# A change to a kernel

A Trainium2 kernel in Tile for eight cores. Each change is traced through the code before it is run; then its result is given, and at the end why.

## The reference

~~~python
import jax, jax.numpy as jnp
from jax import lax
import numpy as np
D_MODEL = 4096
BATCH = 1
SEQ = 256
DEPTH = 1
MEM_LEN = 256
HEAD_DIM = 128
DIL_GROUPS = ((128, 1), (512, 4), (2048, 16))
ATTN_WIDTH = 3 * D_MODEL // 8
CONV_WIDTH = 3 * D_MODEL // 8
XATTN_WIDTH = D_MODEL // 4
MIX_WIDTH = ATTN_WIDTH + CONV_WIDTH + XATTN_WIDTH
N_ATTN_HEADS = ATTN_WIDTH // HEAD_DIM
HEADS_PER_DIL = N_ATTN_HEADS // len(DIL_GROUPS)
N_XATTN_HEADS = 4
XATTN_HEAD_DIM = XATTN_WIDTH // N_XATTN_HEADS
CONV_K = 3
IN_COLS = 4 * ATTN_WIDTH + 4 * CONV_WIDTH + 2 * XATTN_WIDTH
BLOCK = 128
ROPE_THETA = 10000.0
EPS = 1e-6
NEG_INF = -1e30
kernel_name = "hybrid_dilated_conv_memory_layer"
def rms_norm(x, g):
    x32 = x.astype(jnp.float32)
    y = x32 * lax.rsqrt(jnp.mean(x32 * x32, axis=-1, keepdims=True) + EPS)
    return (y * g.astype(jnp.float32)).astype(x.dtype)
def rope(x, pos):
    half = x.shape[-1] // 2
    inv = 1.0 / (ROPE_THETA ** (jnp.arange(half, dtype=jnp.float32) / half))
    ang = pos.astype(jnp.float32)[:, None] * inv[None, :]
    cos = jnp.cos(ang)[:, None, :]
    sin = jnp.sin(ang)[:, None, :]
    x32 = x.astype(jnp.float32)
    x1, x2 = x32[..., :half], x32[..., half:]
    return jnp.concatenate([x1 * cos - x2 * sin, x2 * cos + x1 * sin], axis=-1).astype(x.dtype)
def dilated_window_attention(q, k, v, window, dilation):
    b, s, h, dh = q.shape
    steps = window // dilation
    L = s // dilation
    nb = -(-L // BLOCK)
    Lp = nb * BLOCK
    bd = b * dilation
    def to_sub(t):
        t = t.reshape(b, L, dilation, h, dh).transpose(0, 2, 1, 3, 4).reshape(bd, L, h, dh)
        return jnp.pad(t, ((0, 0), (0, Lp - L), (0, 0), (0, 0)))
    def band(t):
        tp = jnp.pad(t, ((0, 0), (BLOCK, 0), (0, 0), (0, 0))).reshape(bd, nb + 1, BLOCK, h, dh)
        return jnp.concatenate([tp[:, :-1], tp[:, 1:]], axis=2)
    qb = to_sub(q).reshape(bd, nb, BLOCK, h, dh)
    kb = band(to_sub(k))
    vb = band(to_sub(v))
    scores = jnp.einsum('znqhd,znkhd->znhqk', qb, kb,
                        preferred_element_type=jnp.float32) * (dh ** -0.5)
    qi = jnp.arange(BLOCK)[:, None]
    kk = jnp.arange(2 * BLOCK)[None, :]
    dist = qi + BLOCK - kk
    key_pos = (jnp.arange(nb)[:, None, None] - 1) * BLOCK + kk[None]
    valid = (dist >= 0) & (dist <= steps) & (key_pos >= 0)
    scores = jnp.where(valid[None, :, None], scores, NEG_INF)
    lse = jax.nn.logsumexp(scores, axis=-1)
    p = jnp.exp(scores - lse[..., None])
    out = jnp.einsum('znhqk,znkhd->znqhd', p.astype(v.dtype), vb)
    out = out.reshape(b, dilation, Lp, h, dh)[:, :, :L].transpose(0, 2, 1, 3, 4).reshape(b, s, h, dh)
    lse = lse.transpose(0, 1, 3, 2).reshape(b, dilation, Lp, h)[:, :, :L]
    lse = lse.transpose(0, 2, 1, 3).reshape(b, s, h)
    return out, lse
def short_conv(u, w):
    s = u.shape[1]
    up = jnp.pad(u, ((0, 0), (CONV_K - 1, 0), (0, 0)))
    y = up[:, 0:s] * w[0]
    for j in range(1, CONV_K):
        y = y + up[:, j:j + s] * w[j]
    return y
def memory_cross_attention(q, mk, mv):
    scores = jnp.einsum('bshd,bmhd->bhsm', q, mk,
                        preferred_element_type=jnp.float32) * (q.shape[-1] ** -0.5)
    p = jax.nn.softmax(scores, axis=-1)
    return jnp.einsum('bhsm,bmhd->bshd', p.astype(mv.dtype), mv)
def setup_float32(seed: int = 0) -> dict:
    key = jax.random.key(0)
    ks = jax.random.split(key, 10)
    f32 = jnp.float32
    x = jax.random.normal(ks[0], (BATCH, SEQ, D_MODEL), f32)
    mem = jax.random.normal(ks[1], (BATCH, MEM_LEN, D_MODEL), f32)
    pre_norm = 1.0 + 0.05 * jax.random.normal(ks[2], (DEPTH, D_MODEL), f32)
    w_in = jax.random.normal(ks[3], (DEPTH, D_MODEL, IN_COLS), f32) * D_MODEL ** -0.5
    conv_w = jax.random.normal(ks[4], (DEPTH, CONV_K, CONV_WIDTH), f32) * CONV_K ** -0.5
    mem_norm = 1.0 + 0.05 * jax.random.normal(ks[5], (DEPTH, D_MODEL), f32)
    w_mem_kv = jax.random.normal(ks[6], (DEPTH, D_MODEL, 2 * XATTN_WIDTH), f32) * D_MODEL ** -0.5
    w_out = jax.random.normal(ks[7], (DEPTH, MIX_WIDTH, D_MODEL), f32) * MIX_WIDTH ** -0.5
    post_norm = 1.0 + 0.05 * jax.random.normal(ks[8], (DEPTH, D_MODEL), f32)
    return {"x": x, "mem": mem, "pre_norm": pre_norm, "w_in": w_in, "conv_w": conv_w,
            "mem_norm": mem_norm, "w_mem_kv": w_mem_kv, "w_out": w_out,
            "post_norm": post_norm}
def reference_float32(x, mem, pre_norm, w_in, conv_w, mem_norm, w_mem_kv, w_out, post_norm):
    b, s, _ = x.shape
    m_len = mem.shape[1]
    pos = jnp.arange(s)
    mem_pos = jnp.arange(m_len)
    sizes = (ATTN_WIDTH,) * 4 + (CONV_WIDTH,) * 4 + (XATTN_WIDTH,) * 2
    split_pts = [int(c) for c in np.cumsum(sizes)[:-1]]
    for layer in range(DEPTH):
        h = rms_norm(x, pre_norm[layer])
        proj = h @ w_in[layer]
        q_a, k_a, v_a, z_a, u_c, b_c, c_c, z_c, q_x, z_x = jnp.split(proj, split_pts, axis=-1)
        q_a = rope(q_a.reshape(b, s, N_ATTN_HEADS, HEAD_DIM), pos)
        k_a = rope(k_a.reshape(b, s, N_ATTN_HEADS, HEAD_DIM), pos)
        v_a = v_a.reshape(b, s, N_ATTN_HEADS, HEAD_DIM)
        outs, lses = [], []
        for g, (window, dil) in enumerate(DIL_GROUPS):
            sl = slice(g * HEADS_PER_DIL, (g + 1) * HEADS_PER_DIL)
            o, l = dilated_window_attention(q_a[:, :, sl], k_a[:, :, sl], v_a[:, :, sl], window, dil)
            outs.append(o)
            lses.append(l)
        o = jnp.stack(outs, axis=2)
        alpha = jax.nn.softmax(jnp.stack(lses, axis=2), axis=2)
        y_attn = (o * alpha[..., None].astype(o.dtype)).reshape(b, s, ATTN_WIDTH)
        y_attn = y_attn * jax.nn.silu(z_a)
        y_conv = b_c * short_conv(c_c * u_c, conv_w[layer]) * jax.nn.silu(z_c)
        mkv = rms_norm(mem, mem_norm[layer]) @ w_mem_kv[layer]
        mk, mv = jnp.split(mkv, 2, axis=-1)
        mk = rope(mk.reshape(b, m_len, N_XATTN_HEADS, XATTN_HEAD_DIM), mem_pos)
        mv = mv.reshape(b, m_len, N_XATTN_HEADS, XATTN_HEAD_DIM)
        qx = rope(q_x.reshape(b, s, N_XATTN_HEADS, XATTN_HEAD_DIM), pos + m_len)
        y_x = memory_cross_attention(qx, mk, mv).reshape(b, s, XATTN_WIDTH) * jax.nn.silu(z_x)
        y = jnp.concatenate([y_attn, y_conv, y_x], axis=-1) @ w_out[layer]
        x = x + rms_norm(y, post_norm[layer])
    return x
_drawn_inputs = setup_float32
def setup_float32(seed=0):
    import zlib
    import numpy as np
    out = dict(_drawn_inputs(seed))
    spreads = {}
    factors = {'mem_norm': 8.0}
    for name, (base, spread) in spreads.items():
        noise = np.random.default_rng([zlib.crc32(name.encode()), seed]).standard_normal(out[name].shape)
        drawn = base * np.exp(spread * noise) if base else spread * noise
        out[name] = __import__('jax').numpy.asarray(drawn.astype(out[name].dtype))
    for name, factor in factors.items():
        out[name] = (out[name] * factor).astype(out[name].dtype)
    return out
def setup_inputs():
    return {k: jnp.asarray(v).astype(jnp.bfloat16) for k, v in setup_float32(0).items()}
def reference(**inputs):
    out = reference_float32(**{k: v.astype(jnp.float32) for k, v in inputs.items()})
    return jax.tree.map(lambda v: v.astype(jnp.bfloat16), out)
~~~

## The kernel

This version passes the check below. Parts that the changes do not touch are left out, as marked.

~~~python
from contextlib import ExitStack
import ml_dtypes
import numpy as np
import concourse.bass as bass
from concourse import mybir
from concourse.libnrt import (
    PhysicalAddress,
    get_dma_mask_from_physical,
    logical_to_physical_core_id,
# ... lines 10 to 15 stand in the diff
POOL = mybir.EngineType.Pool
EPS = 1e-6
D = 4096
S = 256
KT = 32
def input_shard_spec():
    chip = ("core_a", "core_b", "hbm")
    return {
        "w_out": (None, None, chip),
        "post_norm": (None, chip),
        "mem": (None, None, chip),
        "mem_norm": (None, chip),
    }
def _rope_tables():
    def cs(half, pos):
        inv = 1.0 / (10000.0 ** (np.arange(half, dtype=np.float64) / half))
        ang = inv[:, None] * np.asarray(pos, np.float64)[None, :]
        return np.cos(ang), np.sin(ang)
    pos = np.arange(S)
    c, s = cs(64, pos)
    ca = np.concatenate([c, c], 0)
    sa = np.concatenate([-s, s], 0)
    cx, sx = cs(128, pos + S)
    cm, sm = cs(128, pos)
    one, zero = np.ones((128, S)), np.zeros((128, S))
    per_m = [
        np.stack([ca, sa, cx, sx, one, zero]),
        np.stack([ca, sa, cx, sx, one, zero]),
# ... lines 44 to 50 stand in the diff
    for h in range(2):
        i = np.arange(128)[:, None] + 128 * h
        for g, dil in enumerate((1, 4, 16)):
            d = i - j
            ok = (d >= 0) & (d % dil == 0) & (d // dil <= 128)
            out[h, :, g, :] = np.where(ok, 0.0, -1e30)
    return out.reshape(2, 128, 3 * S)
def _arm_targets(arm):
    node = arm.node_id_4
    r = arm.logical % 8
    chip = arm.logical - r
    got = {}
    for q in range(4):
        ph = logical_to_physical_core_id(chip + r - r % 4 + q, node, trn_type="TRN2")
        got[q] = (
            PhysicalAddress.from_phys(ph),
            get_dma_mask_from_physical(int(arm) % 128, ph),
        )
    return r, got
def _split_engines(masks, counts):
    taken, got = 0, []
    for mask, n in zip(masks, counts):
        free = [e for e in range(16) if mask >> e & 1 and not taken >> e & 1][:n]
        assert len(free) == n, (masks, counts)
        m = sum(1 << e for e in free)
        taken |= m
        got.append(m)
    return got
def kernel(tc, ins, outs):
    nc = tc.nc
    x = ins["x"][0]
    mem = ins["mem"][0]
    w_in = ins["w_in"][0]
    w_mkv = ins["w_mem_kv"][0]
    w_out = ins["w_out"][0]
    conv_w = ins["conv_w"][0]
    pre = ins["pre_norm"]
    memn = ins["mem_norm"]
    post = ins["post_norm"]
    out = outs[0][0]
    groups = [list(range(8))]
    rope_d = nc.inline_tensor(_rope_tables(), name="rope_tabs")
    mask_d = nc.inline_tensor(_masks().astype(ml_dtypes.bfloat16), name="mask_tabs")
# ... lines 94 to 102 stand in the diff
        big = es.enter_context(tc.sbuf_pool(name="big", bufs=1))
        work = es.enter_context(tc.sbuf_pool(name="work", bufs=2))
        one = es.enter_context(tc.sbuf_pool(name="one", bufs=1))
        psum = es.enter_context(tc.psum_pool(name="ps", bufs=6))
        psum_t = es.enter_context(tc.psum_pool(name="pst", bufs=2))
        can1 = one.tile([128, 2816], BF, name="can1")
# ... lines 109 to 135 stand in the diff
        m_v = mem.rearrange("(t p) d -> p t d", p=128)
        wa = w_in[:, 0:6144].rearrange("(kt p) (m g s c) -> p kt m g s c", p=128, m=4, g=3, s=2)
        wx = w_in[:, 12288:14336].rearrange("(kt p) (q s b c) -> p kt q s b c", p=128, q=2, s=2, b=2)
        wm = w_mkv.rearrange("(kt p) (q s b c) -> p kt q s b c", p=128, q=2, s=2, b=2)
        wc = w_in[:, 6144:12288].rearrange("(kt p) (s c) -> p kt s c", p=128, s=4)
        wo = w_out.rearrange("(kt p) c -> p kt c", p=128)
# ... lines 142 to 147 stand in the diff
        for c in range(8):
# ... lines 149 to 155 stand in the diff
            for g in range(3):
                nc.sync.dma_start(
                    out=w[:, :, g * 256 : (g + 1) * 256],
                    in_=wa[:, ks, bass.ds(m_s, 1), g, bass.ds(s_s, 1), :].rearrange(
                        "p k o i d -> p k (o i d)"
                    ),
                )
            nc.sync.dma_start(
                out=w[:, :, 768:1024],
                in_=wx[
                    :, ks, bass.ds(mq_s, 1), bass.ds(s_s, 1), bass.ds(h_s, 1), :
# ... lines 167 to 177 stand in the diff
        w2 = []
        for c in range(2):
            w = wpool.tile([128, 16, 256], BF, name="w")
            nc.sync.dma_start(
                out=w[:],
                in_=wm[
                    :, 16 * c : 16 * c + 16, bass.ds(1 - mq_s, 1), bass.ds(s_s, 1),
                    bass.ds(h_s, 1), :,
                ].rearrange("p k o i b d -> p k (o i b d)"),
            )
            w2.append(w)
        w3 = []
# ... lines 190 to 206 stand in the diff
                nc.sync.dma_start(out=w[:], in_=wo[:, 0:8, :])
            elif c == 1:
                nc.sync.dma_start(out=w[:, 0:4], in_=wo[:, 8:12, :])
# ... lines 210 to 223 stand in the diff
            tp = psum_t.tile([128, 4, S], BF, name="tp")
            for k in range(4):
                for t in range(2):
                    col = c0 + k * 128
                    nc.tensor.transpose(
                        tp[:, k, t * 128 : (t + 1) * 128], src[:, t, col : col + 128], ident[:]
                    )
            nc.vector.tensor_tensor(
                out=dst, in0=tp[:], in1=g.unsqueeze(2).to_broadcast([128, 4, S]), op=ALU.mult
            )
        acc1 = [psum.tile([128, 2, S], F32, name="acc") for _ in range(4)]
        for c in range(8):
            transpose_in(xn, c * 512, xT[:, 4 * c : 4 * c + 4, :], gT[:, 4 * c : 4 * c + 4])
            for k in range(4):
                kk = 4 * c + k
                for u in range(8):
                    nc.tensor.matmul(
                        acc1[u // 2][:, u % 2, :],
                        lhsT=w1[c][:, k, u * 128 : (u + 1) * 128],
                        rhs=xT[:, kk, :],
                        start=(kk == 0 and u % 2 == 0),
# ... lines 245 to 251 stand in the diff
                )
                ms = one.tile([128, 2], F32, name="ms")
                for t in range(2):
                    junk = one.tile([128, 1024], BF, name="junk")
                    nc.scalar.activation(
                        junk[:, 0:512], mn[:, t, :], ACTF.Square, accum_out=ms[:, t : t + 1]
                    )
                nc.vector.tensor_copy(mmsg[:, 1024:1026], ms[:])
                nc.vector.tensor_tensor(
                    out=mmsg[:, 1026:1028], in0=ms[:], in1=mmsg[:, 1024:1026], op=ALU.subtract
                )
                inc = cc.remote_dma_broadcast_einops(
                    mTall[:], mmsg[:], remote_sem=cc.sems[0], repeat="R p s -> S p R s"
                )
                cc.wait_inc(cc.sems[0], inc, acquire=[mTall[:]])
        def rstd_bcast(ss, nm):
            v = one.tile([128, 2], F32, name=nm + "v")
            nc.vector.tensor_scalar(v[:], ss[:], 1.0 / D, EPS, op0=ALU.mult, op1=ALU.add)
            nc.scalar.activation(v[:], v[:], ACTF.Sqrt)
            r = one.tile([128, 2], F32, name=nm + "r")
            nc.vector.reciprocal(r[:], v[:])
            bps = psum_t.tile([128, S], F32, name="tp")
            for t in range(2):
                rb = one.tile([128, 128], F32, name="rb")
                nc.vector.tensor_copy(rb[:], r[:, t : t + 1].to_broadcast([128, 128]))
                nc.tensor.matmul(
                    bps[:, t * 128 : (t + 1) * 128], lhsT=rb[:], rhs=identf[:],
                    start=True, stop=True,
                )
            rbc = one.tile([128, S], F32, name=nm + "rbc")
            nc.vector.tensor_copy(rbc[:], bps[:])
            return rbc
        xsp = one.tile([128, 2, 4], F32, name="xsp")
        for c in range(4):
            for t in range(2):
                junk = one.tile([128, 1024], BF, name="junk")
                nc.scalar.activation(
                    junk[:], xn[:, t, c * 1024 : (c + 1) * 1024], ACTF.Square,
                    accum_out=xsp[:, t, c : c + 1],
                )
        xss = one.tile([128, 2], F32, name="xss")
# ... lines 293 to 301 stand in the diff
            return ap.rearrange("p (t s) -> p t s", t=2)
        def acc(u):
            return acc1[u // 2][:, u % 2, :]
        for u in range(6):
            g, a = divmod(u, 2)
            t1 = work.tile([128, S], F32, name="t1")
            t2 = work.tile([128, S], F32, name="t2")
            nc.vector.tensor_tensor(out=t1[:], in0=acc(u), in1=tab[:, 0, :], op=ALU.mult)
            nc.vector.tensor_tensor(
                out=t2[0:64, :], in0=acc(u)[64:128, :], in1=tab[0:64, 1, :], op=ALU.mult
            )
            nc.vector.tensor_tensor(
                out=t2[64:128, :], in0=acc(u)[0:64, :], in1=tab[64:128, 1, :], op=ALU.mult
            )
            nc.gpsimd.tensor_tensor(out=mR[:, a, :, g, :], in0=th(t1[:]), in1=th(t2[:]), op=ALU.add)
        def rope_pair(a0, a1, cos, sin, outs_):
            for o, (p, q, op) in enumerate(((a0, a1, ALU.subtract), (a1, a0, ALU.add))):
                t1 = work.tile([128, S], F32, name="t1")
                t2 = work.tile([128, S], F32, name="t2")
                nc.vector.tensor_tensor(out=t1[:], in0=p, in1=cos, op=ALU.mult)
                nc.vector.tensor_tensor(out=t2[:], in0=q, in1=sin, op=ALU.mult)
                nc.gpsimd.tensor_tensor(out=outs_[o], in0=th(t1[:]), in1=th(t2[:]), op=op)
        rope_pair(
            acc(6), acc(7), tab[:, 2, :], tab[:, 3, :], [mX[:, :, 0, :], mX[:, :, 1, :]]
        )
        def group_exchange(dst_tile, moves, recv):
            for arm in tc.SwitchCoreId([POOL], n=256):
                r, tgt = _arm_targets(arm)
                lst = moves(r % 4)
                ms = _split_engines([tgt[q][1] for q, *_ in lst], [n for *_, n in lst])
                cc.remote_dma_fused(
                    [
                        bass.RemoteDMATransfer(
                            dma_engine_mask=m,
                            srcs=[s_],
                            dsts=[
                                bass.Dst(
                                    d_, rid=tgt[q][0].rid, pnc=tgt[q][0].pnc, write_sem=recv.sem
                                )
                            ],
                            alu_op=bass.HOSTGEN_ALU_COPY,
                        )
                        for (q, d_, s_, _), m in zip(lst, ms)
                    ]
                )
            cc.wait_inc(recv, 16, acquire=[dst_tile[:]])
        cQ, cK, cV = can1[:, 0:384], can1[:, 384:1152], can1[:, 1152:1920]
        cZ, cQX, cZX = can1[:, 1920:2304], can1[:, 2304:2560], can1[:, 2560:2816]
        def f2(ap):
            return ap.rearrange("p a b -> p (a b)")
        def f3(ap):
            return ap.rearrange("p a b c -> p (a b c)")
        def moves1(m):
            lst = []
            for q in range(4):
                a, h = divmod(q, 2)
                if m in (1, 2):
                    lst.append((q, cK if m == 1 else cV, f3(mR[:, a]), 3))
                else:
                    lst.append((q, cQ if m == 0 else cZ, f2(mR[:, a, h]), 3))
            for h in range(2):
                lst.append((2 * (m % 2) + h, cQX if m < 2 else cZX, f2(mX[:, h]), 2))
            return lst
        group_exchange(can1, moves1, cc.sems[1])
        mss = one.tile([128, 2], F32, name="mss")
        nc.vector.tensor_reduce(
            mss[:],
            mTall[:, :, 1024:1028].rearrange("p r (a t) -> p t r a", t=2),
            axis=AX.XY,
            op=ALU.add,
# ... lines 372 to 378 stand in the diff
                nc.tensor.matmul(
                    acc2[:, u, :],
                    lhsT=w2[kk // 16][:, kk % 16, u * 128 : (u + 1) * 128],
                    rhs=mTall[:, kk // 4, (kk % 4) * S : (kk % 4 + 1) * S],
                    start=(kk == 0 and u == 0),
                    stop=(kk == KT - 1),
                    skip_group_check=True,
                )
        mM = one.tile([128, 2, 2, 128], BF, name="mM", tag="mn")
        rope_pair(
            acc2[:, 0, :], acc2[:, 1, :], tab[:, 4, :], tab[:, 5, :],
            [mM[:, :, 0, :], mM[:, :, 1, :]],
        )
        def moves2(m):
            d_ = f3(can2[:, 1 - m // 2])
            return [(2 * (m % 2) + h, d_, f3(mM[:]), 8) for h in range(2)]
        group_exchange(can2, moves2, cc.sems[2])
        yS = one.tile([128, 3, 128], BF, name="yS")
        yX = one.tile([128, 2, 128], BF, name="yX")
        q3 = cQ.rearrange("p (g s) -> p g s", g=3)
        k4 = cK.rearrange("p (t g s) -> p t g s", t=2, g=3)
        v4 = cV.rearrange("p (t g s) -> p t g s", t=2, g=3)
        sc = one.tile([128, 3, S], F32, name="sc")
        sps0 = psum.tile([128, 2, S], F32, name="acc")
        sps1 = psum.tile([128, 2, S], F32, name="acc")
        sps = [sps0[:, 0, :], sps0[:, 1, :], sps1[:, 0, :]]
        for g in range(3):
            for t in range(2):
                nc.tensor.matmul(
                    sps[g][:, t * 128 : (t + 1) * 128], lhsT=q3[:, g, :], rhs=k4[:, t, g, :],
                    start=True, stop=True, skip_group_check=True,
                )
        mask3 = mask[:].rearrange("p (g s) -> p g s", g=3)
        for g in range(3):
            nc.vector.scalar_tensor_tensor(
                out=sc[:, g, :], in0=sps[g], scalar=128.0**-0.5, in1=mask3[:, g, :],
                op0=ALU.mult, op1=ALU.add,
            )
        def softmax(sc_ap, n, scale, nm):
            nmx = one.tile([128, 1], F32, name=nm + "nmx")
            nc.vector.tensor_reduce(nmx[:], sc_ap, axis=AX.X, op=ALU.max, negate=True)
            if scale != 1.0:
                nc.vector.tensor_scalar(nmx[:], nmx[:], scale, None, op0=ALU.mult)
            p = one.tile([128, n], BF, name=nm + "p")
            ssum = one.tile([128, 1], F32, name=nm + "sum")
            nc.scalar.activation(
                p[:], sc_ap, ACTF.Exp, bias=nmx[:], scale=scale, accum_out=ssum[:]
            )
            rs = one.tile([128, 1], F32, name=nm + "rs")
            nc.vector.reciprocal(rs[:], ssum[:])
            dg = one.tile([128, 128], BF, name=nm + "dg")
            nc.vector.tensor_scalar(dg[:], ident[:], rs[:], None, op0=ALU.mult)
            return p, dg
        p, dg = softmax(sc[:].rearrange("p g s -> p (g s)"), 3 * S, 1.0, "a")
        vps = psum_t.tile([128, 6, 128], BF, name="tp")
        for t in range(2):
            for g in range(3):
                nc.tensor.transpose(vps[:, t * 3 + g, :], v4[:, t, g, :], ident[:])
        vt = one.tile([128, 6, 128], BF, name="vt")
        nc.vector.tensor_copy(vt[:], vps[:])
        pT = one.tile([128, 6, 128], BF, name="pT")
        for half in range(2):
            pps = psum.tile([128, 3, 128], F32, name="acc")
            for b in range(3):
                blk = half * 3 + b
                nc.tensor.matmul(
                    pps[:, b, :], lhsT=p[:, blk * 128 : (blk + 1) * 128], rhs=dg[:],
                    start=True, stop=True, skip_group_check=True,
# ... lines 447 to 449 left out
        for g in range(3):
            for t in range(2):
                nc.tensor.matmul(
                    ops[:, g, :], lhsT=vt[:, t * 3 + g, :], rhs=pT[:, g * 2 + t, :],
                    start=(t == 0), stop=(t == 1), skip_group_check=True,
                )
        zz = one.tile([128, 5, 128], F32, name="zz")
        zcat = can1[:, 1920:2304].rearrange("p (g s) -> p g s", g=3)
        nc.scalar.activation(zz[:, 0:3, :], zcat, ACTF.Tanh, scale=0.5)
        zxc = cZX.rearrange("p (g s) -> p g s", g=2)
        nc.scalar.activation(zz[:, 3:5, :], zxc, ACTF.Tanh, scale=0.5)
        nc.vector.scalar_tensor_tensor(
            out=zz[:, 0:3, :], in0=zz[:, 0:3, :], scalar=1.0, in1=zcat, op0=ALU.add, op1=ALU.mult
        )
        nc.vector.scalar_tensor_tensor(
            out=zz[:, 3:5, :], in0=zz[:, 3:5, :], scalar=1.0, in1=zxc, op0=ALU.add, op1=ALU.mult
        )
        nc.vector.scalar_tensor_tensor(
            out=yS[:], in0=ops[:], scalar=0.5, in1=zz[:, 0:3, :],
            op0=ALU.mult, op1=ALU.mult,
        )
        inc = cc.remote_dma_broadcast_einops(
            ySall[:], yS[:], remote_sem=cc.sems[3], repeat="R p j s -> S p R j s"
        )
        cc.wait_inc(cc.sems[3], inc, acquire=[ySall[:]])
        mk = can2[:, 0]
        mv = can2[:, 1]
        qx = cQX.rearrange("p (u s) -> p u s", u=2)
        xps = psum.tile([128, S], F32, name="acc")
        for t in range(2):
            for u in range(2):
                nc.tensor.matmul(
                    xps[:, t * 128 : (t + 1) * 128], lhsT=qx[:, u, :], rhs=mk[:, t, u, :],
                    start=(u == 0), stop=(u == 1), skip_group_check=True,
                )
        px, dgx = softmax(xps[:], S, 256.0**-0.5, "x")
        mvps = psum_t.tile([128, 4, 128], BF, name="tp")
        for t in range(2):
            for u in range(2):
                nc.tensor.transpose(mvps[:, t * 2 + u, :], mv[:, t, u, :], ident[:])
        mvt = one.tile([128, 4, 128], BF, name="mvt")
        nc.vector.tensor_copy(mvt[:], mvps[:])
        pxps = psum.tile([128, 2, 128], F32, name="acc")
        for t in range(2):
            nc.tensor.matmul(
                pxps[:, t, :], lhsT=px[:, t * 128 : (t + 1) * 128], rhs=dgx[:],
                start=True, stop=True, skip_group_check=True,
            )
        pxT = one.tile([128, 2, 128], BF, name="pxT")
        nc.scalar.copy(pxT[:], pxps[:])
        oxps = psum.tile([128, 2, 128], F32, name="acc")
        for u in range(2):
            for t in range(2):
                nc.tensor.matmul(
                    oxps[:, u, :], lhsT=mvt[:, t * 2 + u, :], rhs=pxT[:, t, :],
                    start=(t == 0), stop=(t == 1), skip_group_check=True,
                )
        nc.vector.scalar_tensor_tensor(
            out=yX[:], in0=oxps[:], scalar=0.5, in1=zz[:, 3:5, :],
            op0=ALU.mult, op1=ALU.mult,
        )
        inc = cc.remote_dma_broadcast_einops(
# ... lines 512 to 596 stand in the diff
        cc = ces.enter_context(
            tc.collective(replica_groups=groups, shared_outs=[finall[:]], sems=2)
# ... lines 599 to 618 stand in the diff
            nc.scalar.activation(sqj[:, 0:512], po[:], ACTF.Square, accum_out=pss[:])
            nc.vector.tensor_tensor(out=msg[:, 0:512], in0=po[:], in1=gpost[:], op=ALU.mult)
            nc.vector.tensor_copy(msg[:, 512:513], pss[:])
            nc.vector.tensor_tensor(
                out=msg[:, 513:514], in0=pss[:], in1=msg[:, 512:513], op=ALU.subtract
            )
            fin = finall[:, t]
            inc = cc.remote_dma_broadcast_einops(
                fin, msg[:], remote_sem=cc.sems[t], repeat="R p s -> S p R s"
            )
            cc.wait_inc(cc.sems[t], inc, acquire=[fin])
            parts = fin[:, :, 512:514]
            v = work.tile([128, 1], F32, name="fv")
            nc.vector.tensor_reduce(v[:], parts, axis=AX.XY, op=ALU.add)
            nc.vector.tensor_scalar(v[:], v[:], 1.0 / D, EPS, op0=ALU.mult, op1=ALU.add)
            nc.scalar.activation(v[:], v[:], ACTF.Sqrt)
            nc.vector.reciprocal(v[:], v[:])
            for hf in range(2):
                ot = wpool.tile([128, 4, 512], BF, name="w")
                nc.vector.scalar_tensor_tensor(
                    out=ot[:],
                    in0=fin[:, 4 * hf : 4 * hf + 4, 0:512],
                    scalar=v[:],
                    in1=xn[:, t, hf * 2048 : (hf + 1) * 2048].rearrange("p (r c) -> p r c", r=4),
                    op0=ALU.mult,
                    op1=ALU.add,
                )
                nc.sync.dma_start(
                    out=out[t * 128 : (t + 1) * 128, hf * 2048 : (hf + 1) * 2048],
                    in_=ot[:].rearrange("p r c -> p (r c)"),
                )
        ces.close()
~~~

## The check

Each version is built for the chip and then run in the instruction-level simulator with its race detector on. The run must end, and the outputs must be finite and agree with the reference within bounds. A version can fail by a data race, a semaphore race, a deadlock, NaN or inf, wrong values, a read of memory that it has not written, or a refusal by the build. The simulator fills memory that was never written with NaN and refuses most reads of bytes that still belong to an earlier tile. Tile gives a tile its slot at its first write; tiles of one tag take their slots in the order in which the code first writes them, while other ready work may be reordered; a deadlock over slots is found when the kernel is built.

## Change 1, to the kernel above

~~~diff
--- before.py
+++ after.py
@@ -10,6 +10,7 @@
 )
 BF = mybir.dt.bfloat16
 F32 = mybir.dt.float32
+F16 = mybir.dt.float16
 ALU = mybir.AluOpType
 ACTF = mybir.ActivationFunctionType
 AX = mybir.AxisListType
@@ -44,7 +45,7 @@
         np.stack([one, zero, one, zero, cm, sm]),
         np.stack([one, zero, one, zero, cm, sm]),
     ]
-    return np.stack(per_m).astype(np.float32)
+    return np.stack(per_m).astype(np.float16)
 def _masks():
     out = np.zeros((2, 128, 3, S), np.float32)
     j = np.arange(S)[None, :]
@@ -94,9 +95,14 @@
     ident_np = np.eye(128, dtype=np.float32)
     identf_d = nc.inline_tensor(ident_np, name="ident_f")
     ident_d = nc.inline_tensor(ident_np.astype(ml_dtypes.bfloat16), name="ident_b")
+    sel_np = np.zeros((2, 128, 2), np.float32)
+    sel_np[0, :, 0] = 1.0
+    sel_np[1, :, 0] = 0.5
+    sel_np[1, :, 1] = 0.5
+    sel_d = nc.inline_tensor(sel_np, name="sel_tab")
     def core_idx(eng):
         pid = eng.partition_id()
-        return pid, eng.snap(pid // 4), eng.snap(pid % 4), eng.snap(pid % 2)
+        return eng.snap(pid // 2), eng.snap(pid // 4), eng.snap(pid % 4), eng.snap(pid % 2)
     with ExitStack() as es:
         consts = es.enter_context(tc.sbuf_pool(name="consts", bufs=1))
         wpool = es.enter_context(tc.sbuf_pool(name="wts", bufs=10))
@@ -109,27 +115,27 @@
         can2 = one.tile([128, 2, 2, 2, 128], BF, name="can2")
         ySall = one.tile([128, 8, 3, 128], BF, name="ySall")
         yXall = one.tile([128, 8, 2, 128], BF, name="yXall")
-        yTall = one.tile([128, 8, S], BF, name="yTall")
-        yHall = one.tile([128, 8, S], BF, name="yHall")
+        can3 = one.tile([128, 2, 258], BF, name="can3")
+        can4 = one.tile([128, 258], BF, name="can4")
+        yTall = one.tile([128, 8, 2, 128], BF, name="yTall")
+        yHall = one.tile([128, 8, 128], BF, name="yHall")
         mTall = big.tile([128, 8, 1028], BF, name="mTall", tag="mT")
         ces = ExitStack()
         cc = ces.enter_context(
             tc.collective(
                 replica_groups=groups,
-                shared_outs=[t[:] for t in (can1, can2, ySall, yXall, yTall, yHall, mTall)],
-                sems=7,
-            )
-        )
-        pid_s, s_s, m_s, h_s = core_idx(nc.sync)
-        pid_a, s_a, m_a, h_a = core_idx(nc.scalar)
+                shared_outs=[t[:] for t in (can1, can2, can3, can4, ySall, yXall, yTall, yHall, mTall)],
+                sems=9,
+            )
+        )
+        gam = consts.tile([64, 128], BF, name="gam")
+        nc.vector.memset(gam[:], 0.0)
         ident = consts.tile([128, 128], BF, name="ident")
         nc.scalar.dma_start(out=ident[:], in_=ident_d[:, :])
-        gam = consts.tile([128, 128], BF, name="gam")
-        nc.vector.memset(gam[:], 0.0)
         nc.scalar.dma_start(out=gam[0:32, :], in_=pre[0].rearrange("(j p) -> j p", p=128))
         nc.scalar.dma_start(out=gam[32:36, :], in_=memn[0].rearrange("(j p) -> j p", p=128))
-        nc.scalar.dma_start(out=gam[64:67, :], in_=conv_w[:, bass.ds(pid_a * 192, 128)])
-        nc.scalar.dma_start(out=gam[96:99, 0:64], in_=conv_w[:, bass.ds(pid_a * 192 + 128, 64)])
+        j_s, s_s, m_s, h_s = core_idx(nc.sync)
+        j_a, s_a, m_a, h_a = core_idx(nc.scalar)
         xn = big.tile([128, 2, D], BF, name="xn")
         mn = one.tile([128, 2, 512], BF, name="mn", tag="mn")
         x_v = x.rearrange("(t p) d -> p t d", p=128)
@@ -142,6 +148,8 @@
         mq_s = nc.sync.snap(m_s // 2)
         identf = consts.tile([128, 128], F32, name="identf")
         tab = consts.tile([128, 6, S], F32, name="rope")
+        tab16 = consts.tile([128, 6, S], F16, name="rope16")
+        gcv = consts.tile([16, 128], BF, name="gcv")
         mask = consts.tile([128, 3 * S], BF, name="mask")
         gpost = consts.tile([128, 512], BF, name="gpost")
         w1 = []
@@ -149,7 +157,7 @@
             nc.sync.dma_start(
                 out=xn[:, :, c * 512 : (c + 1) * 512], in_=x_v[:, :, c * 512 : (c + 1) * 512]
             )
-            if c == 1:
+            if c == 4:
                 nc.sync.dma_start(out=mn[:], in_=m_v)
             w = wpool.tile([128, 4, 1024], BF, name="w")
             ks = slice(4 * c, 4 * c + 4)
@@ -167,11 +175,11 @@
                 ].rearrange("p k o i b d -> p k (o i b d)"),
             )
             w1.append(w)
-            if c == 3:
-                nc.scalar.dma_start(out=identf[:], in_=identf_d[:, :])
-                nc.sync.dma_start(
-                    out=tab[:], in_=rope_d[bass.ds(m_s, 1)].rearrange("o t p s -> p (o t) s")
-                )
+            if c == 5:
+                nc.sync.dma_start(out=identf[:], in_=identf_d[:, :])
+        nc.sync.dma_start(
+            out=tab16[:], in_=rope_d[bass.ds(m_s, 1)].rearrange("o t p s -> p (o t) s")
+        )
         nc.sync.dma_start(
             out=mask[:], in_=mask_d[bass.ds(h_s, 1)].rearrange("o p s -> p (o s)")
         )
@@ -190,17 +198,25 @@
         k0 = 0
         while k0 < KT:
             n = min(5, KT - k0)
-            w = wpool.tile([128, n, 4, 192], BF, name="w")
-            for s in range(4):
+            w = wpool.tile([128, n, 2, 384], BF, name="w")
+            for q in range(2):
                 nc.sync.dma_start(
-                    out=w[:, :, s, :], in_=wc[:, k0 : k0 + n, s, bass.ds(pid_s * 192, 192)]
+                    out=w[:, :, q, :],
+                    in_=wc[
+                        :, k0 : k0 + n, bass.ds(2 * q + h_s, 1), bass.ds(j_s * 384, 384)
+                    ].rearrange("p k o c -> p k (o c)"),
                 )
             w3.append(w)
             k0 += n
+        for t in range(3):
+            nc.sync.dma_start(
+                out=gcv[5 * t : 5 * t + 3, :], in_=conv_w[:, bass.ds(j_s * 384 + t * 128, 128)]
+            )
+        sel = consts.tile([128, 2], F32, name="sel")
+        nc.sync.dma_start(out=sel[:], in_=sel_d[bass.ds(h_s, 1)].rearrange("o p s -> p (o s)"))
         nc.sync.dma_start(out=gpost[:], in_=post[0:1, :].partition_broadcast(128))
         w5 = []
-        cv = w_out[1536:3072].rearrange("(r q) c -> q r c", q=192)
-        ch = w_out[1536:3072].rearrange("(j e q) c -> e q j c", e=2, q=192)
+        cv = w_out[1536:3072].rearrange("(j t p) c -> p j t c", t=3, p=128)
         for c in range(4):
             w = wpool.tile([128, 8, 512], BF, name="w")
             if c == 0:
@@ -210,14 +226,14 @@
                 nc.sync.dma_start(out=w[:, 4:8], in_=wo[:, 24:28, :])
             elif c == 2:
                 nc.sync.dma_start(out=w[:, 0:4], in_=wo[:, 28:32, :])
-                nc.sync.dma_start(out=w[0:64, 4:8], in_=ch[0, 128:192])
-                nc.sync.dma_start(out=w[64:128, 4:8], in_=ch[1, 128:192])
+                nc.sync.dma_start(out=w[:, 4:8], in_=cv[:, :, 2, :])
             else:
-                nc.sync.dma_start(out=w[:], in_=cv[0:128])
+                for t in range(2):
+                    nc.sync.dma_start(out=w[:, 4 * t : 4 * t + 4], in_=cv[:, :, t, :])
             w5.append(w)
-        gps = psum_t.tile([128, 128], BF, name="tp")
-        nc.tensor.transpose(gps[:], gam[:], ident[:])
-        gT = consts.tile([128, 128], F32, name="gT")
+        gps = psum_t.tile([128, 64], BF, name="tp")
+        nc.tensor.transpose(gps[:], gam[:], ident[0:64, 0:64])
+        gT = consts.tile([128, 64], F32, name="gT")
         nc.vector.tensor_copy(gT[:], gps[:])
         xT = big.tile([128, KT, S], BF, name="xT")
         def transpose_in(src, c0, dst, g):
@@ -245,7 +261,7 @@
                         stop=(kk == KT - 1),
                         skip_group_check=True,
                     )
-            if c == 1:
+            if c == 6:
                 mmsg = one.tile([128, 1028], BF, name="mmsg")
                 transpose_in(
                     mn, 0, mmsg[:, 0:1024].rearrange("p (k s) -> p k s", k=4), gT[:, 32:36]
@@ -293,9 +309,7 @@
         nc.vector.tensor_reduce(xss[:], xsp[:], axis=AX.X, op=ALU.add)
         rx = rstd_bcast(xss, "x")
         for q in range(4):
-            nc.gpsimd.tensor_tensor(out=tab[:, q, :], in0=tab[:, q, :], in1=rx[:], op=ALU.mult)
-        r2 = one.tile([128, S], F32, name="r2")
-        nc.gpsimd.tensor_tensor(out=r2[:], in0=rx[:], in1=rx[:], op=ALU.mult)
+            nc.gpsimd.tensor_tensor(out=tab[:, q, :], in0=tab16[:, q, :], in1=rx[:], op=ALU.mult)
         mR = one.tile([128, 2, 2, 3, 128], BF, name="mR")
         mX = one.tile([128, 2, 2, 128], BF, name="mX")
         def th(ap):
@@ -372,7 +386,7 @@
         )
         rm = rstd_bcast(mss, "m")
         for q in range(4, 6):
-            nc.gpsimd.tensor_tensor(out=tab[:, q, :], in0=tab[:, q, :], in1=rm[:], op=ALU.mult)
+            nc.gpsimd.tensor_tensor(out=tab[:, q, :], in0=tab16[:, q, :], in1=rm[:], op=ALU.mult)
         acc2 = psum.tile([128, 2, S], F32, name="acc")
         for kk in range(KT):
             for u in range(2):
@@ -512,85 +526,92 @@
             yXall[:], yX[:], remote_sem=cc.sems[4], repeat="R p j s -> S p R j s"
         )
         cc.wait_inc(cc.sems[4], inc, acquire=[yXall[:]])
-        def conv3(src, ps, cwt, nm):
-            t_ = one.tile([128, S], F32, name="ccv")
-            tmp = t_[ps]
-            nc.vector.tensor_scalar(tmp, src[ps, 0:S], cwt[ps, 0:1], None, op0=ALU.mult)
-            for j in (1, 2):
-                nc.vector.scalar_tensor_tensor(
-                    out=tmp, in0=src[ps, j : j + S], scalar=cwt[ps, j : j + 1], in1=tmp,
-                    op0=ALU.mult, op1=ALU.add,
-                )
-            return tmp
-        def conv_out(u, b, c, z, ps, zps, cwt, y, nm):
-            zs = one.tile([128, S], F32, name="czs")
-            nc.vector.tensor_tensor(out=zs[zps, :], in0=z, in1=rx[zps, :], op=ALU.mult)
-            zt = one.tile([128, S], F32, name="czt")
-            nc.scalar.activation(zt[zps, :], zs[zps, :], ACTF.Tanh, scale=0.5)
-            zr = one.tile([128, S], F32, name="czr")
-            nc.gpsimd.tensor_tensor(out=zr[zps, :], in0=zs[zps, :], in1=rx[zps, :], op=ALU.mult)
-            us = one.tile([128, S], F32, name="cus")
-            nc.vector.tensor_tensor(out=us[ps, :], in0=u, in1=r2[ps, :], op=ALU.mult)
-            cu = one.tile([128, 2 + S], F32, name="ccu")
-            nc.gpsimd.memset(cu[:, 0:2], 0.0)
-            nc.vector.tensor_tensor(out=cu[ps, 2 : 2 + S], in0=c, in1=us[ps, :], op=ALU.mult)
-            bz = one.tile([128, S], F32, name="cbz")
-            nc.vector.scalar_tensor_tensor(
-                out=bz[ps, :], in0=zt[zps, :], scalar=1.0, in1=zr[zps, :],
-                op0=ALU.add, op1=ALU.mult,
-            )
-            nc.vector.tensor_tensor(out=bz[ps, :], in0=b, in1=bz[ps, :], op=ALU.mult)
-            cv_ = conv3(cu, ps, cwt, nm + "cv")
-            nc.vector.scalar_tensor_tensor(
-                out=y, in0=cv_, scalar=0.5, in1=bz[ps, :], op0=ALU.mult, op1=ALU.mult
-            )
-        wH = big.tile([128, KT, 4, 64], BF, name="wH", tag="mT")
-        for c, w in enumerate(w3):
-            n = min(5, KT - 5 * c)
-            nc.vector.tensor_copy(wH[:, 5 * c : 5 * c + n], w[:, :, :, 128:192])
-        lo, hi, full = slice(0, 64), slice(64, 128), slice(0, 128)
+        def conv_half(a0, a1, n, nm):
+            rb_ = rx[:].unsqueeze(1).to_broadcast([128, n, S])
+            bz = one.tile([128, n, S], F32, name="cbz")
+            nc.vector.tensor_tensor(out=bz[:], in0=a1, in1=rb_, op=ALU.mult)
+            tz = one.tile([128, n, S], F32, name="ctz")
+            nc.scalar.activation(tz[:], bz[:], ACTF.Tanh, scale=0.5)
+            nc.gpsimd.tensor_tensor(out=bz[:], in0=bz[:], in1=rb_, op=ALU.mult)
+            nc.vector.tensor_scalar(
+                tz[:], tz[:], sel[:, 1:2], sel[:, 0:1], op0=ALU.mult, op1=ALU.add
+            )
+            nc.vector.tensor_tensor(out=bz[:], in0=bz[:], in1=tz[:], op=ALU.mult)
+            pr = one.tile([128, n, 2 + S], BF, name=nm + "pr")
+            nc.vector.memset(pr[:, :, 0:2], 0.0)
+            nc.vector.tensor_tensor(out=pr[:, :, 2 : 2 + S], in0=a0, in1=bz[:], op=ALU.mult)
+            return pr
+        def conv_moves(pr, dst, n):
+            def moves(m):
+                h = m % 2
+                lst = []
+                for q in range(2):
+                    for t in range(n):
+                        lst.append(
+                            (m - h + q, dst[t][:, 0:130], pr[:, t, 128 * q : 128 * q + 130], 8 // n)
+                            if h == 0
+                            else (
+                                m - h + q, dst[t][:, 130:258],
+                                pr[:, t, 2 + 128 * q : 130 + 128 * q], 8 // n,
+                            )
+                        )
+                return lst
+            return moves
+        def conv_y(src, ts, y):
+            for src_, t, y_ in zip(src, ts, y):
+                cwt = gcT[:, 5 * t : 5 * t + 3]
+                tmp = work.tile([128, 128], F32, name="ccv")
+                nc.vector.tensor_scalar(tmp[:], src_[:, 0:128], cwt[:, 0:1], None, op0=ALU.mult)
+                for j in (1, 2):
+                    nc.vector.scalar_tensor_tensor(
+                        out=tmp[:], in0=src_[:, j : j + 128], scalar=cwt[:, j : j + 1], in1=tmp[:],
+                        op0=ALU.mult, op1=ALU.add,
+                    )
+                nc.vector.tensor_tensor(out=y_, in0=tmp[:], in1=src_[:, 130:258], op=ALU.mult)
+        gps = psum_t.tile([128, 16], BF, name="tp")
+        nc.tensor.transpose(gps[:], gcv[:], ident[0:16, 0:16])
+        gcT = consts.tile([128, 16], F32, name="gcT")
+        nc.vector.tensor_copy(gcT[:], gps[:])
         acc3 = [psum.tile([128, 2, S], F32, name="acc") for _ in range(2)]
         for kk in range(KT):
-            for u in range(4):
-                nc.tensor.matmul(
-                    acc3[u // 2][:, u % 2, :],
-                    lhsT=w3[kk // 5][:, kk % 5, u, 0:128],
-                    rhs=xT[:, kk, :],
-                    start=(kk == 0 and u % 2 == 0),
-                    stop=(kk == KT - 1),
-                    skip_group_check=True,
-                )
-        yT = one.tile([128, S], BF, name="yT")
-        conv_out(
-            acc3[0][:, 0, :], acc3[0][:, 1, :], acc3[1][:, 0, :], acc3[1][:, 1, :],
-            full, full, gT[:, 64:67], yT[:], "T",
-        )
+            for q in range(2):
+                for t in range(2):
+                    nc.tensor.matmul(
+                        acc3[q][:, t, :],
+                        lhsT=w3[kk // 5][:, kk % 5, q, t * 128 : (t + 1) * 128],
+                        rhs=xT[:, kk, :],
+                        start=(kk == 0 and t == 0),
+                        stop=(kk == KT - 1),
+                        skip_group_check=True,
+                    )
+        prT = conv_half(acc3[0][:], acc3[1][:], 2, "T")
+        dT = [can3[:, t] for t in range(2)]
+        group_exchange(can3, conv_moves(prT, dT, 2), cc.sems[7])
+        yT = one.tile([128, 2, 128], BF, name="yT")
+        conv_y(dT, (0, 1), [yT[:, t] for t in range(2)])
         inc = cc.remote_dma_broadcast_einops(
-            yTall[:], yT[:], remote_sem=cc.sems[5], repeat="R p s -> S p R s"
+            yTall[:], yT[:], remote_sem=cc.sems[5], repeat="R p t s -> S p R t s"
         )
         cc.wait_inc(cc.sems[5], inc, acquire=[yTall[:]])
         acc4 = psum.tile([128, 2, S], F32, name="acc")
         for kk in range(KT):
-            for u in range(2):
-                nc.tensor.matmul(
-                    acc4[:, u, :],
-                    lhsT=wH[:, kk, 2 * u : 2 * u + 2, :].rearrange("p s c -> p (s c)"),
+            for q in range(2):
+                nc.tensor.matmul(
+                    acc4[:, q, :],
+                    lhsT=w3[kk // 5][:, kk % 5, q, 256:384],
                     rhs=xT[:, kk, :],
-                    start=(kk == 0 and u == 0),
+                    start=(kk == 0 and q == 0),
                     stop=(kk == KT - 1),
                     skip_group_check=True,
                 )
-        yH = one.tile([128, S], BF, name="yH")
-        conv_out(
-            acc4[lo, 0, :], acc4[hi, 0, :], acc4[lo, 1, :], acc4[hi, 1, :],
-            lo, hi, gT[:, 96:99], yH[lo, :], "H",
-        )
+        prH = conv_half(acc4[:, 0:1, :], acc4[:, 1:2, :], 1, "H")
+        group_exchange(can4, conv_moves(prH, [can4[:]], 1), cc.sems[8])
+        yH = one.tile([128, 128], BF, name="yH")
+        conv_y([can4[:]], (2,), [yH[:]])
         inc = cc.remote_dma_broadcast_einops(
-            yHall[lo], yH[lo, :], remote_sem=cc.sems[6], repeat="R p s -> S p R s"
-        )
-        cc.wait_inc(cc.sems[6], inc, acquire=[yHall[lo]])
-        pairs = yHall[:].rearrange("p (j e) s -> p j e s", e=2)
-        nc.vector.tensor_copy(pairs[hi, :, 0, :], pairs[lo, :, 1, :])
+            yHall[:], yH[:], remote_sem=cc.sems[6], repeat="R p s -> S p R s"
+        )
+        cc.wait_inc(cc.sems[6], inc, acquire=[yHall[:]])
         ces.close()
         finall = big.tile([128, 2, 8, 514], BF, name="finall", tag="mT")
         ces = ExitStack()
@@ -599,20 +620,21 @@
         )
         for t in range(2):
             po = psum.tile([128, 512], F32, name="acc")
-            tk = slice(t * 128, (t + 1) * 128)
             order = []
             for kt in range(12):
                 order.append((kt // 8, kt % 8, ySall[:, 2 * (kt % 4) + t, kt // 4, :]))
             for kt in range(8):
                 order.append((1 + kt // 4, (4 + kt) % 8, yXall[:, 2 * (kt // 2) + t, kt % 2, :]))
-            for r in range(8):
-                order.append((3, r, yTall[:, r, tk]))
+            for u in range(2):
+                for j in range(4):
+                    order.append((3, 4 * u + j, yTall[:, 2 * j + t, u, :]))
             for j in range(4):
-                order.append((2, 4 + j, pairs[:, j, 0, tk]))
-            for n, (c, k, lhsT) in enumerate(order):
-                nc.tensor.matmul(
-                    po[:], lhsT=lhsT, rhs=w5[c][:, k, :], start=(n == 0), stop=(n == 31)
-                )
+                order.append((2, 4 + j, yHall[:, 2 * j + t, :]))
+            with tc.manual_schedule(engines={mybir.EngineType.PE}):
+                for n, (c, k, lhsT) in enumerate(order):
+                    nc.tensor.matmul(
+                        po[:], lhsT=lhsT, rhs=w5[c][:, k, :], start=(n == 0), stop=(n == 31)
+                    )
             msg = work.tile([128, 514], BF, name="msg")
             sqj = one.tile([128, 1024], BF, name="junk")
             pss = work.tile([128, 1], F32, name="pss")
~~~

### Trace

1. The diff, hunk by hunk.
- F16 alias; `_rope_tables` returns float16.
- `sel_np` [2,128,2] and `sel_d` are new; `core_idx` returns `pid // 2` first.
- `can3` [128,2,258] and `can4` [128,258] are new; `yTall` is [128,8,2,128], `yHall` [128,8,128]; `sems=9`.
- `gam` shrinks to [64,128], keeps its memset and loses the conv rows.
- `tab16` [128,6,256] F16 and `gcv` [16,128] BF join `consts`; `mn` loads at c == 4; `identf` moves to the sync queue at c == 5; `tab16` is loaded instead of `tab`.
- `w3` tiles become [128,n,2,384]; new DMAs fill `gcv`, `sel`; `cv` is re-viewed for `w5[2]`, `w5[3]`.
- `gps`/`gT` are 64 wide; the mem block moves to c == 6; `tab` is written from `tab16`; `r2` goes.
- The conv section becomes `conv_half`, `conv_moves`, `conv_y`, a second `gps` transpose, and exchanges on `cc.sems[7]` and `[8]`; `wH` goes.
- The output order is re-indexed under `tc.manual_schedule` on PE.

2. `gam`: `nc.vector.memset(gam[:], 0.0)` covers all 64 rows, then DMAs fill rows 0 to 31 and 32 to 35. The transpose reads 64 rows with `ident[0:64, 0:64]`. `gT` is used at columns 0 to 31 and `gT[:, 32:36]`. Every byte read has a writer.

3. `tab`: is any plane read before it is written? q 0 to 3 are written from `tab16` times `rx`, q 4 and 5 from `tab16` times `rm`. Readers use planes 0 to 3 after the first loop and 4, 5 after the second. GpSimd operands are all SBUF. Float16 rope values are off by at most about 5e-4, finer than bf16. Closed.

4. Column choice for conv. `wc` has s = u, b, c, z. q = 0, 1 picks 2q + h: h = 0 takes u (0) and c (2); h = 1 takes b (1) and z (3). Columns are j·384 to j·384 + 383, j = 0 to 3, reaching 1536. A `w3` tile is 5·2·384·2 = 7680 bytes, below the 8192 of a `w1` tile. The last n is 2 (k0 = 30).

5. `conv_half`. For h = 0, sel is (1.0, 0): `tz` becomes tanh·0 + 1 = 1, so `pr` = u·c·rx². For h = 1, sel is (0.5, 0.5): `tz` becomes sigmoid(z·rx), so `pr` = b·rx·silu(z·rx). Both match the reference. `bz` is overwritten on GpSimd after the tanh reads it; Tile tracks that write-after-read. Each Vector op has at most one PSUM tensor, as the Trainium skill's PSUM page requires.

6. The exchange. For core m = 3, h = 1: targets m − h + q = 2, 3. With n = 2 there are four transfers at `8 // n` = 4 engines, 16 in all; with n = 1, two at 8. A receiver hears from both partners: 2·2·4 = 16, or 2·8 = 16. `cc.wait_inc(recv, 16, ...)` fits both, and sems 7 and 8 are fresh. Widths: h = 0 writes 0:130, h = 1 writes 130:258, so all 258 columns arrive. The source for q = 1 is `pr[:, t, 128:258]`, the end of the 258 padded columns. Whether every mask has eight free engines cannot be seen; `moves2` already asks 8 + 8 for two targets of the same half chip.

7. PSUM groups. `acc3[q]` holds t = 0, 1 in one 2 KiB bank, with `start` only at kk == 0 and t == 0. The t = 1 group then finds its bits clear and overwrites, the idiom the skill's PSUM page names as working. `acc4` does the same over q.

8. `gcv`. Writers: `out=gcv[5 * t : 5 * t + 3, :]`.
- t = 0 writes rows 0, 1, 2.
- t = 1 writes rows 5, 6, 7.
- t = 2 writes rows 10, 11, 12.

Nine rows of 16 are written. Reader: `nc.tensor.transpose(gps[:], gcv[:], ident[0:16, 0:16])`, which names all 16 rows. Who writes rows 3, 4, 8, 9, 13, 14 and 15? `gcv = consts.tile([16, 128], BF, name="gcv")` is followed by no memset; the only memsets are on `gam` and on `pr[:, :, 0:2]`. The span from the allocation to the transpose is printed, and the omitted lines 447 to 449 lie inside the attention section between the `pps` matmul and the `ops` use, where `gcv` has no role visible. So 7·128 elements are read without ever being written.

9. Would those rows be harmless, since `conv_y` uses only columns 5t to 5t + 2? The skill's TensorE page describes the transpose as a matmul, `in.T @ identity`, over the partition dimension. Column 0 of partition c is the sum over r of gcv[r, c]·ident[r, 0]; r = 3 contributes NaN·0 = NaN. If arithmetic is used, all of `gps` becomes NaN; if values only move, seven columns are NaN. In both cases the instruction reads unwritten bytes, and `nc.vector.tensor_copy(gcT[:], gps[:])` reads the NaN. This is on every core and every schedule.

10. Remaining places. `sel` is fully loaded with 128 rows of 2. `yTall[:, 2 * j + t, u, :]` pairs with `w[:, 4 * t : 4 * t + 4] = cv[:, :, t, :]`, row 1536 + 384j + 128u + p; `yHall` pairs with `cv[:, :, 2, :]` in `w5[2]` at 4 + j. Indices agree.

11. Slots of tag "w": 8 + 2 + 7 + 4 = 21 over 10. `w5[3]` takes the slot of `w3[0]`, free after `acc4`; nothing `acc4` needs follows it on the sync queue. No cycle. `finall` follows `mTall` on tag `mT`, whose readers end with `acc2`.

12. Weighing. One certain fault stands: the transpose over `gcv[:]` reads seven rows that nothing writes. It comes before `conv_y`, and no earlier fault was found. The forecast is a failure as a read of never-written memory; a report as NaN on the way is the nearest alternative, since the fill is NaN.

Verdict before the run: it reads memory that it has not written, or goes out of bounds (chance of passing: 6 in 100).

### Result

The version produced NaN or inf.

~~~text
concourse.bass_interp.WorkerFailure: Worker process crashed during simulation: 4 (exit code 1), 5 (exit code 1), 6 (exit code 1)
Worker 4 raised bass_rust.NonfiniteError: tp_1392 has 896 nan elements, 43.75%
(The other workers' errors are in this exception's `raised`, and on stderr.)
~~~

## Trying a fix

Step 8 found this fault. `tp_1392` is `gps`, [128, 16] of tag `tp`: 2048 elements, of which 7 columns of 128 make the message's 896, or 43.75%. Step 9's value-moving case applies. One repair is to give `gcv` rows 3, 4, 8, 9, 13, 14 and 15 finite values before the transpose.

~~~diff
--- before.py
+++ after.py
@@ -151,4 +151,5 @@
         tab16 = consts.tile([128, 6, S], F16, name="rope16")
         gcv = consts.tile([16, 128], BF, name="gcv")
+        nc.vector.memset(gcv[:], 0.0)
         mask = consts.tile([128, 3 * S], BF, name="mask")
         gpost = consts.tile([128, 512], BF, name="gpost")
~~~

The memset writes all 16 rows from partition 0, and Tile makes the three `gcv` loads wait for it, so the transpose reads zeros or weights only. No tile, byte of space or semaphore is added. The load on the sync queue gains one wait on an early Vector instruction that depends on nothing. The remaining risk is a fault after the transpose that the NaN hid, in the exchanges on `cc.sems[7]` and `cc.sems[8]` or the output order; steps 6 and 10 hold there. Chance of passing: 88 in 100.

The patched version passed the check.

The run confirms that zeros in the unwritten rows of `gcv` are enough for the check, and that the NaN hid no second fault there; the patched version was not run on a chip. The patch only quiets the check: it puts zeros where the NaN stood and changes no value that `conv_y` uses. It keeps the whole change and adds one memset, on which the `gcv` loads wait.

## Why change 1 failed

The deciding rule comes from the check: memory that was never written holds NaN, the transpose moves it into `gps`, and an instruction such as `nc.vector.tensor_copy(gcT[:], gps[:])` that reads NaN stops the run, whether or not those columns are used later.

Before the change the conv rows lay in `gam`, and `nc.vector.memset(gam[:], 0.0)` covered the gaps between its loads. The change moved those rows to `gcv` and left the memset behind. The transpose moves the unwritten rows 3, 4, 8, 9, 13, 14 and 15 into columns of the same numbers, which `conv_y` never reads.

On a chip. Only the checker objects to this; by the code and the pages no harm to the result on a chip follows (not run).

The trace in hindsight. Step 8 decided it. Step 12 ranked "a read of never-written memory" first and "NaN on the way" as the alternative; the report was the alternative, from the same cause.

The result settles step 9's open choice: values move in the simulator's transpose, and "all of `gps` becomes NaN" did not happen.

Step 11 is false in "8 + 2 + 7 + 4 = 21 over 10": the four `ot` tiles also carry the name "w", giving 25; its conclusion on `w5[3]` and `w3[0]` is unaffected.

Step 6 left the free engines per mask open, and the patched version, with the same exchange, builds and runs.

To carry over. When a change packs small loads into a padded tile and then transposes the whole tile, list the rows each DMA fills. Where the whole output of the transpose is then copied, to pass this check the gaps must be written too or left out of the transpose, even if their columns of the copy are never read.
